# A change to a kernel

A Trainium2 kernel in raw Bass. Each change is traced through the code before it is run; then its result is given, and at the end why.

## The inputs

From the reference program:

~~~python
D_MODEL = 1024
BATCH = 1
SEQ = 256
DEPTH = 2
HEAD_DIM = 64
FOX_HEADS = 8
SB_HEADS = 8
DIFF_HEADS = 4
DIFF_VDIM = 2 * HEAD_DIM
FOX_WIDTH = FOX_HEADS * HEAD_DIM
SB_WIDTH = SB_HEADS * HEAD_DIM
DIFF_QK_WIDTH = DIFF_HEADS * 2 * HEAD_DIM
DIFF_V_WIDTH = DIFF_HEADS * DIFF_VDIM
BRANCH_WIDTH = 512
N_BRANCHES = 3
Q_BLOCK = 128
FFN_DIM = 3584
N_EXPERTS = 8
TOP_K = 2
RMS_EPS = 1e-6
ALIBI_MAX_BIAS = 8.0
N_DENSE = (DEPTH + 1) // 2
N_MOE = DEPTH // 2
SPLIT_SIZES = (FOX_WIDTH, FOX_WIDTH, FOX_WIDTH, FOX_HEADS,
               SB_WIDTH, SB_WIDTH, SB_WIDTH,
               DIFF_QK_WIDTH, DIFF_QK_WIDTH, DIFF_V_WIDTH,
               N_BRANCHES * D_MODEL)
IN_DIM = sum(SPLIT_SIZES)
kernel_name = 'hybrid_fox_stickbreak_diffattn_moe_block'
_drawn_inputs = setup_inputs
def setup_inputs(seed: int = 0) -> dict:
    key = jax.random.key(seed)
    ks = jax.random.split(key, 20)
    f32 = jnp.float32
    def nrm(k, shape, s):
        return jax.random.normal(k, shape, f32) * s
    return {
        'x': nrm(ks[0], (BATCH, SEQ, D_MODEL), 1.0),
        'c': nrm(ks[1], (BATCH, D_MODEL), 1.0),
        'w_ada': nrm(ks[2], (DEPTH, 2, D_MODEL, 3 * D_MODEL), D_MODEL ** -0.5),
        'b_ada': nrm(ks[3], (DEPTH, 2, 3 * D_MODEL), 0.01),
        'norm_g': 1.0 + nrm(ks[4], (DEPTH, 4, D_MODEL), 0.02),
        'w_in': nrm(ks[5], (DEPTH, D_MODEL, IN_DIM), D_MODEL ** -0.5),
        'fox_f_bias': 2.0 + nrm(ks[6], (DEPTH, FOX_HEADS), 0.5),
        'diff_lambda': nrm(ks[7], (DEPTH, 4, HEAD_DIM), 0.1),
        'diff_subln_g': 1.0 + nrm(ks[8], (DEPTH, DIFF_VDIM), 0.02),
        'w_branch': nrm(ks[9], (DEPTH, N_BRANCHES, BRANCH_WIDTH, D_MODEL), BRANCH_WIDTH ** -0.5),
        'w_out': nrm(ks[10], (DEPTH, D_MODEL, D_MODEL), D_MODEL ** -0.5),
        'ffn_w_gate': nrm(ks[11], (N_DENSE, D_MODEL, FFN_DIM), D_MODEL ** -0.5),
        'ffn_w_up': nrm(ks[12], (N_DENSE, D_MODEL, FFN_DIM), D_MODEL ** -0.5),
        'ffn_w_down': nrm(ks[13], (N_DENSE, FFN_DIM, D_MODEL), FFN_DIM ** -0.5),
        'moe_router': nrm(ks[14], (N_MOE, D_MODEL, N_EXPERTS), D_MODEL ** -0.5),
        'moe_w_gate': nrm(ks[15], (N_MOE, N_EXPERTS, D_MODEL, FFN_DIM), D_MODEL ** -0.5),
        'moe_w_up': nrm(ks[16], (N_MOE, N_EXPERTS, D_MODEL, FFN_DIM), D_MODEL ** -0.5),
        'moe_w_down': nrm(ks[17], (N_MOE, N_EXPERTS, FFN_DIM, D_MODEL), FFN_DIM ** -0.5),
    }
def setup_inputs(seed=0):
    import zlib
    import numpy as np
    out = dict(_drawn_inputs(seed))
    spreads = {}
    factors = {}
    for name, (base, spread) in spreads.items():
        noise = np.random.default_rng([zlib.crc32(name.encode()), seed]).standard_normal(out[name].shape)
        drawn = base * np.exp(spread * noise) if base else spread * noise
        out[name] = __import__('jax').numpy.asarray(drawn.astype(out[name].dtype))
    for name, factor in factors.items():
        out[name] = (out[name] * factor).astype(out[name].dtype)
    return out
~~~

## The kernel

This version passes the check below. Parts that the changes do not touch are left out, as marked.

~~~python
import math
from contextlib import ExitStack
import concourse.bass as bass
from concourse import mybir
F32 = mybir.dt.float32
F32R = mybir.dt.float32r
I32 = mybir.dt.int32
ACT = mybir.ActivationFunctionType
ALU = mybir.AluOpType
AX = mybir.AxisListType
P = 128
D = 1024
SEQ = 256
TILES = SEQ // P
KC = D // P
HEAD = 64
NE = 8
FFN = 3584
NB = 512
UC = 2
FB = FFN // NB
HALF = D // NB
# ... lines 23 to 36 left out
MIX_UNITS = 80
STEP_UNITS = 12
PASS_UNITS = STEP_UNITS * FB
MAX_OVER = 3
# ... lines 41 to 43 left out
FT = 4
MOE_ORDER = [("g", 0), ("u", 0), ("g", 1), ("u", 1), ("d", 0), ("g", 2), ("u", 2), ("d", 1), ("g", 3), ("u", 3),
             ("d", 2), ("d", 3)]
MOE_AT = {key: 4 * i for i, key in enumerate(MOE_ORDER)}
MOE_UNITS = 4 * len(MOE_ORDER)
# ... lines 49 to 55 left out
JOBS = [(kind, n, 0) for n in range(3) for kind in "qkv"]
# ... lines 57 to 110 left out
def build(nc, x, c, w_ada, b_ada, norm_g, w_in, fox_f_bias, diff_lambda, diff_subln_g, w_branch,
# ... lines 112 to 114 left out
    with ctx:
        def sb(name, shape, dt=F32, into=ctx):
            line = LINE if name in FED_TO_PE else ALIGN
            gap = -(-(-nc.sbuf_base // 32) * 32) % line
            if gap:
                into.enter_context(nc.sbuf_tensor(f"before_{name}", [P, gap // 4], F32))
            return into.enter_context(nc.sbuf_tensor(name, shape, dt))
        def sem(name):
            return ctx.enter_context(nc.semaphore(name))
        xs = sb("xs", [P, TILES, D])
# ... lines 125 to 142 left out
        diag = sb("diag", [P, TILES, P])
        full = sb("full", [P, 2, UC, SEQ])
        mod_gate = sb("mod_gate", [P, D])
        mod_junk = sb("mod_junk", [P, D])
# ... lines 147 to 150 left out
        ident = sb("ident", [P, P])
# ... lines 152 to 155 left out
        stat = sb("stat", [P, 16])
# ... lines 157 to 160 left out
        eps_col = sb("eps_col", [P, 1])
# ... lines 162 to 165 left out
        staged = sb("staged", [P, TILES, NB], into=mix)
# ... lines 167 to 203 left out
        gate_s = sb("gate_s", [P, TILES, NB], into=ffn_stack)
        act_s = sb("act_s", [P, TILES, NB], into=ffn_stack)
        ffn_stack.close()
        moe_stack = ExitStack()
# ... lines 208 to 210 left out
        xg_hi = sb("xg_hi", [P, KC, P], F32R, into=moe_stack)
        xg_lo = sb("xg_lo", [P, KC, P], F32R, into=moe_stack)
        xrow = sb("xrow", [P, D], into=moe_stack)
        e_act = sb("e_act", [P, WIDE], into=moe_stack)
        pick_rows = sb("pick_rows", [P, TILES, P], into=moe_stack)
        slots = sb("slots", [P, P], into=moe_stack)
        rt = sb("rt", [P, 20, TILES, NE], into=moe_stack)
        route = sb("route", [P, 2, TILES, NE], into=moe_stack)
        rank = sb("rank", [P, TILES, NE], into=moe_stack)
        index = sb("index", [P, NE], into=moe_stack)
# ... lines 221 to 226 stand in the diff
        e_out = ada_bias
# ... lines 228 to 234 stand in the diff
        raw_landed = [sem(f"raw_landed{i}") for i in range(RAW)]
        moe_landed = [sem(f"moe_landed{i}") for i in range(MOE_RAW)]
        hi_ready, lo_ready, unit_used = sem("hi_ready"), sem("lo_ready"), sem("unit_used")
        ada_landed = [sem(f"ada_landed{i}") for i in range(ADA)]
        ada_used, bias_landed, bias_used = sem("ada_used"), sem("bias_landed"), sem("bias_used")
        start_landed = [sem(f"start_landed{i}") for i in range(KC)]
        start_used, x_landed, c_landed = sem("start_used"), sem("x_landed"), sem("c_landed")
        small_landed, gpre_landed, gpost_landed = sem("small_landed"), sem("gpre_landed"), sem("gpost_landed")
        router_landed, consts_ready, mixconst_ready = sem("router_landed"), sem("consts_ready"), sem("mixconst_ready")
        mask_ready, c_ready = sem("mask_ready"), sem("c_ready")
        sums_bcast, gate_ready, scale_ready = sem("sums_bcast"), sem("gate_ready"), sem("scale_ready")
        rows_blank, xhat_ready, g_turned = sem("rows_blank"), sem("xhat_ready"), sem("g_turned")
        y_squared, y_scaled, y_summed = sem("y_squared"), sem("y_scaled"), sem("y_summed")
        rstd_ready, x_ready, diag_ready = sem("rstd_ready"), sem("x_ready"), sem("diag_ready")
        hT_filled, hT_half, hT_ready = sem("hT_filled"), sem("hT_half"), sem("hT_ready")
        job_read, merged_ready = sem("job_read"), sem("merged_ready")
        wff_half, wff_ready = sem("wff_half"), sem("wff_ready")
        fpre_ready, fsoft_ready, logf_ready = sem("fpre_ready"), sem("fsoft_ready"), sem("logf_ready")
        cumrows_ready, cummov_ready = sem("cumrows_ready"), sem("cummov_ready")
        scores_done, max_ready, exp_done, comb_done = (
            sem("scores_done"), sem("max_ready"), sem("exp_done"), sem("comb_done"))
        soft_ready, loga_ready = sem("soft_ready"), sem("loga_ready")
        t_filled, t_half, t_read = sem("t_filled"), sem("t_half"), sem("t_read")
        values_done, o_ready = sem("values_done"), sem("o_ready")
        mT_filled, mT_half, mT_ready = sem("mT_filled"), sem("mT_half"), sem("mT_ready")
        lam_a, lam_b = sem("lam_a"), sem("lam_b")
        dsum_ready, drstd_ready, dscaled = sem("dsum_ready"), sem("drstd_ready"), sem("dscaled")
        silu_done, act_done, ccur_ready = sem("silu_done"), sem("act_done"), sem("ccur_ready")
# ... lines 263 to 268 stand in the diff
        wr_half, wr_ready = sem("wr_half"), sem("wr_ready")
        router_done, wdiff_ready, wexp_ready, sel_ready = (
            sem("router_done"), sem("wdiff_ready"), sem("wexp_ready"), sem("sel_ready"))
        count_read, xg_modulated = sem("count_read"), sem("xg_modulated")
        full_by_act, full_by_dve = sem("full_by_act"), sem("full_by_dve")
        count_done, passes_ready, moeconst_ready = sem("count_done"), sem("passes_ready"), sem("moeconst_ready")
        rows_picked, xg_half, xg_ready, summed = sem("rows_picked"), sem("xg_half"), sem("xg_ready"), sem("summed")
        act_own, dve_own, pool_own, stored = sem("act_own"), sem("dve_own"), sem("pool_own"), sem("stored")
# ... lines 277 to 284 left out
        FFN_AT = [MIX_UNITS, 2 * MIX_UNITS + PASS_UNITS]
# ... lines 286 to 316 left out
        def unit_source(layer, i):
            j, c0, _, _ = UNITS[i]
            kind, n, col = JOBS[j]
# ... lines 320 to 330 left out
        def half_rows(tile, n0=0):
            return tile.rearrange("p (a n) -> p a n", a=HALF)
        def y_block(s, i, t):
            c = i if s % 2 else 1 - i
            return ps[:, 2 * c + t], slice(c * NB, (c + 1) * NB)
# ... lines 336 to 341 left out
        def y_units(s, i):
            return [MIX_UNITS, MIX_AT[1], FFN_AT[1]][s] - (2 if i == 0 else 0)
# ... lines 344 to 360 left out
        def _(sp):
# ... lines 362 to 448 left out
            def block_of(rows, b):
                rows = rows.rearrange("(b p) n -> b p n", p=P)
                return rows[b] if isinstance(b, int) else rows[bass.ds(b, 1)].rearrange("o p n -> (o p) n")
# ... lines 452 to 460 left out
            def moe(pas, e, begun=0):
                first = isinstance(pas, int) and pas == 0
                for i in range(begun, MOE_UNITS):
                    if first and i < MOE_RAW:
                        sp.wait_ge(lo_ready, FFN_AT[1])
# ... lines 466 to 470 left out
                    if i == 12 and not first:
                        sp.wait_ge(out_copied, pas)
                        sp.wait_ge(rows_zeroed, 16 * len(BLANK))
                        sp.dma_start(block_of(out_rows, pas - 1), e_out[:]).then_inc(out_stored, 16)
                    if i == 25:
# ... lines 476 to 478 left out
                        sp.dma_start(xrow[:], block_of(slot_rows, pas + 1)).then_inc(xrow_landed, 16)
                    if i == 38:
                        if not first:
                            sp.wait_ge(out_stored, pas * 16)
                        sp.sem_inc(out_free, 1)
            sp.dma_start(c_col[:], c.rearrange("b (p k) -> p (b k)", p=P)).then_inc(c_landed, 16)
            for k in range(KC):
                sp.dma_start(ada_start[:, k], ada_rows(0)[k][:, 0:2 * D].rearrange(
                    "p (a n) -> p a n", a=2)).then_inc(start_landed[k], 16)
                if k == 0:
                    sp.wait_ge(consts_ready, 1)
                    sp.wait_ge(rows_blank, 1)
                    for part, tile in enumerate((ada_bias, g_post)):
                        sp.dma_start(tile[0:1, :], b_ada[0, 0:1, part * D:(part + 1) * D]).then_inc(bias_landed, 16)
                elif k == 1:
                    sp.dma_start(xs[:], x.rearrange("b (t p) d -> p (b t) d", p=P)).then_inc(x_landed, 16)
# ... lines 495 to 499 left out
            sp.wait_ge(lo_ready, FFN_AT[1])
# ... lines 501 to 504 left out
            sp.wait_ge(gate_ready, 3)
            sp.dma_start(g_post[:], rows_of_g(1, 3)).then_inc(gpost_landed, 16)
            sp.wait_ge(y_squared, 12)
            moe(0, 0, MOE_RAW // 2)
            with sp.Fori(1, NE) as e:
                moe(e, e)
            sp.wait_ge(passes_ready, 1)
            passes = sp.value_load(expert_i[0:1, MAX_OVER:MAX_OVER + 1], min_val=NE, max_val=NE + MAX_OVER)
            for j in range(MAX_OVER):
# ... lines 514 to 522 stand in the diff
            sp.wait_ge(stored, 16 * TILES)
        @block.gpsimd
        def _(pool):
            own = Own(pool, pool_own)
            own(nc.gpsimd.memset(ada_bias[:], 0.0))
            own(nc.gpsimd.memset(ones[:], 1.0))
            own(nc.gpsimd.memset(eps_col[:], EPS))
            own(nc.gpsimd.memset(one_col[:], 1.0))
            own(nc.gpsimd.memset(ident[:], 0.0))
            own(nc.gpsimd.affine_select(out=ident[:], in_=ident[:], compare_op=ALU.not_equal, fill=1.0,
# ... lines 533 to 537 left out
            for layer in range(2):
                if layer:
                    pool.wait_ge(y_squared, 8)
# ... lines 541 to 567 left out
            pool.wait_ge(y_squared, 12)
# ... lines 569 to 571 left out
            own(nc.gpsimd.iota(rank[:], pattern=[[0, TILES], [-1, NE]], base=NE, channel_multiplier=0,
                               allow_small_or_imprecise_dtypes=True))
            nc.gpsimd.iota(index[:], pattern=[[1, NE]], base=0, channel_multiplier=0,
                           allow_small_or_imprecise_dtypes=True).then_inc(moeconst_ready, 1)
            def row_at(q, t):
                return bass.IndirectOffsetOnAxis(ap=row_i[:, q, t:t + 1], axis=0)
            pool.wait_ge(rows_zeroed, 16 * len(BLANK))
            pool.wait_ge(xhat_ready, 2)
            pool.wait_ge(row_ready, 1)
            for t in range(TILES):
# ... lines 582 to 588 stand in the diff
                                                 in_offset=row_at(q, t)).then_inc(back_landed[t], 16)
        @block.tensor
        def _(pe):
            mm = nc.tensor.matmul
            def unit(u, banks, stationary, c0, opens, closes):
                s = u[0] % SPLIT
                pe.wait_ge(lo_ready, place(u) + 1)
                for t, bank in enumerate(banks):
# ... lines 597 to 601 left out
                return last.then_inc(unit_used, 1)
# ... lines 603 to 624 left out
            def modulation(s):
# ... lines 626 to 634 left out
                if s:
                    bank = 6 if s == 2 else 4
                    on_zeros(bank, 4)
                    pe.wait_ge(x_ready, 2 * s - 1)
# ... lines 639 to 662 left out
            def mixer(layer):
# ... lines 664 to 748 left out
                def pair_scores(k):
# ... lines 750 to 761 left out
                    for half in range(2):
                        diag = banks[half].rearrange("p (a n) -> p a n", n=P)[:, 0::2]
# ... lines 764 to 800 left out
                for i, (j, c0, opens, closes) in enumerate(UNITS):
                    kind, n, col = JOBS[j]
# ... lines 803 to 863 left out
            def moe(pas):
                def group(kind, f, units=range(4)):
                    banks = {"g": [4] if f == FT - 1 else [4, 5], "u": [5] if f == FT - 1 else [6, 7], "d": [0, 1]}[kind]
                    for k in units:
# ... lines 868 to 870 left out
                        cols = len(banks) * NB
                        n = MOE_SIZE[i] // cols
                        for b, bank in enumerate(banks):
                            for c in range(n):
                                if kind != "d":
# ... lines 876 to 879 left out
                                    hi, lo = eT_hi[:, n * k + c], eT_lo[:, n * k + c]
                                at = slice(c * cols + b * NB, c * cols + (b + 1) * NB)
                                opens = k == 0 and c == 0 and (kind != "d" or f == 0)
                                closes = k == 3 and c == n - 1 and (kind != "d" or f == FT - 1)
# ... lines 884 to 889 stand in the diff
                    n, bank = (4, 5) if f == FT - 1 else (8, 6)
                    for k in range(n):
                        last = nc.tensor.transpose(ps[:, bank + k // 4, (k % 4) * P:(k % 4 + 1) * P],
                                                   e_act[:, k * P:(k + 1) * P], ident[:])
                    last.then_inc(aT_filled, 1)
                if isinstance(pas, int):
# ... lines 896 to 903 left out
                for f in (1, 2):
# ... lines 905 to 909 left out
                    group("u", f)
                    if f == 1:
                        if isinstance(pas, int):
                            pe.wait_ge(count_read, 1)
# ... lines 914 to 926 stand in the diff
                                               xrow[:, k * P:(k + 1) * P], ident[:])
                last.then_inc(xT_filled, 1)
                pe.wait_ge(aT_ready, moe_steps(3, pas))
                group("d", 2, (0, 1))
                turn(3)
# ... lines 932 to 937 stand in the diff
                    for t in range(TILES):
                        last = mm(ps[:, 6 + k // 4, (k % 4) * P:(k % 4 + 1) * P], xs[:, t, k * P:(k + 1) * P],
                                  pick_rows[:, t], start=t == 0, stop=t == TILES - 1)
                    if k % 4 == 3:
# ... lines 942 to 971 left out
            mm(ps[:, 1, 0:NE], tri_strict[:], chosen[0], start=True, stop=True)
            mm(ps[:, 1, NE:2 * NE], ones[:], chosen[0], start=True, stop=False)
            mm(ps[:, 1, NE:2 * NE], tri_strict[:], chosen[1], start=False, stop=True)
            mm(ps[:, 1, 2 * NE:3 * NE], ones[:], chosen[0], start=True, stop=False)
            mm(ps[:, 1, 2 * NE:3 * NE], ones[:], chosen[1], start=False, stop=True).then_inc(count_done, 1)
            on_zeros(4, 3)
            gather_first()
            moe(0)
            pe.wait_ge(passes_ready, 1)
# ... lines 981 to 986 stand in the diff
            go = nc.scalar.activation
            def split(u):
                const, step = u
                act.wait_ge(raw_landed[raw_slot(u)[0]], landings(u))
                if not (isinstance(step, int) and place(u) < SPLIT):
                    act.wait_ge(unit_used, place(u) - SPLIT + 1)
                go(w_hi[:, const % SPLIT], raw_slot(u)[1], ACT.Copy).then_inc(hi_ready, 1)
# ... lines 994 to 996 left out
                    split((done[0], 0))
                    done[0] += 1
            def use_silu():
                nc.scalar.preload_act_table_set("silu_and_others")
# ... lines 1001 to 1025 stand in the diff
                for t in range(TILES):
                    if s:
                        act.wait_ge(x_ready, 2 * (s - 1) + t + 1)
                    elif t == 0:
                        act.wait_ge(x_landed, 16)
                    own(go(mod_junk[:], xs[:, t], ACT.Square, accum_out=stat[:, 10 + t:11 + t]))
                    own(go(stat[:, 12 + t:13 + t], stat[:, 10 + t:11 + t], ACT.Ln, bias=eps_col[:, 0:1],
                           scale=1.0 / D))
                    go(stat[:, 14 + t:15 + t], stat[:, 12 + t:13 + t], ACT.Exp, scale=-0.5).then_inc(rstd_ready, 1)
# ... lines 1035 to 1037 left out
                for b in range(KC // UC):
# ... lines 1039 to 1048 left out
                    go(hT_hi[:, UC * b:UC * b + UC], full[:, b % 2], ACT.Copy).then_inc(hT_half, 1)
                    if s == 0 and b < 2:
                        split_to(2 + b)
                if s == 1:
                    act.wait_ge(router_landed, 16)
                    go(wr_split[:, :, 0], wr[:], ACT.Copy).then_inc(wr_half, 1)
                elif s == 3:
                    for t in range(TILES):
                        go(h[:, t], xs[:, t], ACT.Copy, scale=stat[:, 14 + t:15 + t]).then_inc(xhat_ready, 1)
                    for i in range(2):
                        first_block(i)
            def first_block(i):
                act.wait_ge(moe_landed[i], moe_landings(i, 0))
                go(moe_w(i)[0], moe_raw(i), ACT.Copy).then_inc(hi_ready, 1)
            def mixer(layer):
                heads0, uses0 = NH * layer, NT * layer
                base = MIX_AT[layer]
                def job_wait(j):
                    act.wait_ge(unit_used, base + JOB_END[j] + 1)
                def event(e):
                    what = e[1]
                    if what == "wff":
                        act.wait_ge(small_landed, 64 * (layer + 1))
                        go(wff_split[:, :, 0], wff[:], ACT.Copy).then_inc(wff_half, 1)
                    elif what == "consts":
# ... lines 1074 to 1077 left out
                        go(mask_r[:], maskf.rearrange("p (m k) -> p m k", m=2), ACT.Copy).then_inc(mask_ready, 1)
                    elif what == "logf":
# ... lines 1080 to 1082 left out
                        go(fgate[:, 2], fgate[:, 1], ACT.Ln, bias=one_col[:, 0:1]).then_inc(fsoft_ready, 1)
# ... lines 1084 to 1089 left out
                    elif what == "evac":
                        j = e[2]
                        kind, n, _ = JOBS[j]
# ... lines 1093 to 1112 left out
                    elif what == "exp":
# ... lines 1114 to 1123 left out
                        for m in range(2 if branch == DIFF else 1):
                            bank, buf = (4 + m, m) if branch == DIFF else (4 + k % 2, k % 2)
                            for b in range(TILES):
                                at = slice(b * P, b * P + (b + 1) * P)
                                col = 2 * m + b
                                last = go(probs[:, buf, at], ps[:, bank, at], ACT.Exp,
                                          bias=hstat[:, k % 4, col:col + 1],
                                          accum_out=hstat[:, k % 4, 4 + col:5 + col])
# ... lines 1132 to 1190 left out
            def moe(pas):
# ... lines 1192 to 1241 left out
                go(xg_hi[:], xg_full, ACT.Copy).then_inc(xg_half, 1)
                splits(46, 48)
            def result(n):
                act.wait_ge(unit_used, n * MOE_UNITS + FFN_AT[1])
                act.wait_ge(out_free, n)
                go(half_rows(e_out), ps[:, 0:2], ACT.Copy).then_inc(out_copied, 1)
# ... lines 1248 to 1269 left out
            go(rs[:, 5], rs[:, 4], ACT.Exp).then_inc(wexp_ready, 1)
            use_silu()
            for half in range(2):
# ... lines 1273 to 1280 left out
                go(by_chunk(xg_hi)[:, half], by_chunk(xg_full)[:, half], ACT.Copy).then_inc(xg_half, 1)
            moe(0)
            act.wait_ge(passes_ready, 1)
            passes = act.value_load(expert_i[0:1, MAX_OVER:MAX_OVER + 1], min_val=NE, max_val=NE + MAX_OVER)
# ... lines 1285 to 1292 stand in the diff
            tt, ts, stt = nc.vector.tensor_tensor, nc.vector.tensor_scalar, nc.vector.scalar_tensor_tensor
            copy = nc.vector.tensor_copy
            reduce = nc.vector.tensor_reduce
            def split(u):
                dve.wait_ge(hi_ready, place(u) + 1)
                tt(w_lo[:, u[0] % SPLIT], raw_slot(u)[1], w_hi[:, u[0] % SPLIT].bitcast(F32), ALU.subtract
# ... lines 1299 to 1304 left out
            def piece(p, s, part, c0, bias=None):
# ... lines 1306 to 1309 left out
                if bias is not None:
                    dve.wait_ge(bias_landed, 16 * (bias + 1))
# ... lines 1312 to 1315 left out
                if bias is not None:
                    dve.wait_ge(ada_used, p[0] + 1)
                    dve.sem_inc(bias_used, 1)
            def gate(s):
# ... lines 1320 to 1322 left out
                tt(half_rows(mod_gate), ps[:, bank:bank + 2], half_rows(g_post), ALU.mult).then_inc(gate_ready, 1)
            def scale(s):
                dve.wait_ge(sums_bcast, 1 + 2 * s)
                sums = ps[:, sums_bank(s), 0:2 * KC].rearrange("p (a k) -> p a k", a=2)
                stt(mod_col[:, 0], sums[:, 0], 1.0, g_col[:, :, s], ALU.add, ALU.mult).then_inc(scale_ready, 1)
# ... lines 1328 to 1350 stand in the diff
                    scale(s)
                dve.wait_ge(scale_ready, 2 * s + 2)
                for b in range(KC // UC):
                    if b % 2 == 0:
# ... lines 1355 to 1359 left out
                        dve.sem_inc(full_by_dve, 1)
                    dve.wait_ge(hT_half, 4 * s + b + 1)
                    tt(hT_lo[:, UC * b:UC * b + UC], full[:, b % 2], hT_hi[:, UC * b:UC * b + UC].bitcast(F32),
                       ALU.subtract).then_inc(hT_ready, 1)
                    if s == 0 and b < 2:
                        split_to(2 + b)
                if s == 1:
                    dve.wait_ge(wr_half, 1)
                    tt(wr_split[:, :, 1], wr[:], wr_split[:, :, 0].bitcast(F32), ALU.subtract).then_inc(wr_ready, 1)
            def modulated(out, rows, k):
                return ts(out, rows, mod_col[:, 0, k:k + 1], mod_col[:, 1, k:k + 1], ALU.mult, ALU.add)
            def diagonals(s):
                if s:
                    dve.wait_ge(x_ready, 2 * s)
                for t in range(TILES):
                    dve.wait_ge(rstd_ready, 4 * s + t + 1)
                    ts(diag[:, t], ident[:], stat[:, 14 + t:15 + t], None, ALU.mult).then_inc(diag_ready, 1)
            def mixer(layer):
                heads0, uses0 = NH * layer, NT * layer
                base = MIX_AT[layer]
                def event(e):
# ... lines 1381 to 1385 left out
                    elif what == "ff":
# ... lines 1387 to 1389 left out
                        tt(fgate[:, 0], fgate[:, 0], pre[:, 1], ALU.add).then_inc(fpre_ready, 1)
                        dve.wait_ge(fpre_ready, layer + 1)
                        dve.sem_inc(t_read, 1)
                    elif what == "lam":
# ... lines 1394 to 1398 left out
                        stt(fgate[:, 3], fgate[:, 0], 0.0, fgate[:, 2], ALU.min, ALU.subtract).then_inc(logf_ready, 1)
                    elif what == "cum":
# ... lines 1401 to 1406 left out
                        dve.sem_inc(cumrows_ready, 1)
# ... lines 1408 to 1515 left out
            def ffn(u0):
# ... lines 1517 to 1536 left out
                with dve.Fori(1, FB) as f:
# ... lines 1538 to 1540 left out
                    copy(c_cur[:], c_silu[:, bass.ds(f, 1)]).then_inc(ccur_ready, 1)
# ... lines 1542 to 1552 left out
            def moe_split(i, pas):
                whi, wlo = moe_w(i)
                dve.wait_ge(hi_ready, moe_place(i, pas) + 1)
                tt(wlo, moe_raw(i), whi.bitcast(F32), ALU.subtract).then_inc(lo_ready, 1)
            def moe(pas):
# ... lines 1558 to 1560 left out
                def product(f):
                    dve.wait_ge(silu_done, moe_steps(f, pas) + 1)
                    dve.wait_ge(unit_used, moe_place(MOE_AT["u", f] + 4, pas))
# ... lines 1564 to 1581 left out
                    splits(0, 11)
                    product(0)
                splits(11, 13)
                turned(0)
                splits(13, 19)
# ... lines 1587 to 1594 stand in the diff
                product(3)
                splits(43, 44)
                splits(44, 45)
                turned(3)
                splits(45, 47)
                dve.wait_ge(xg_half, pas + 3)
                tt(xg_lo[:], xg_full, xg_hi[:].bitcast(F32), ALU.subtract).then_inc(xg_ready, 1)
                splits(47, 48)
            def pick_first():
                for t in range(TILES):
# ... lines 1605 to 1610 stand in the diff
                own(copy(rt[:, 0], both[:, 0]))
                own(tt(rt[:, 0], rt[:, 0], both[:, 1], ALU.add))
                for a in range(2):
                    logits, equal, first, hot = rt[:, 5 * a], rt[:, 5 * a + 1], rt[:, 5 * a + 2], rt[:, 5 * a + 3]
                    own(reduce(rs[:, 2 * a], logits, AX.X, ALU.max))
                    own(tt(equal, logits, bc(rs[:, 2 * a]), ALU.is_equal))
                    own(tt(first, equal, rank[:], ALU.mult))
                    own(reduce(rs[:, 2 * a + 1], first, AX.X, ALU.max))
                    own(tt(hot, first, bc(rs[:, 2 * a + 1]), ALU.is_equal))
                    if a == 0:
                        own(stt(rt[:, 5], hot, FAR, logits, ALU.mult, ALU.add))
                tt(rs[:, 4], rs[:, 2], rs[:, 0], ALU.subtract).then_inc(wdiff_ready, 1)
                own(tt(route[:, 1], rt[:, 3], rt[:, 8], ALU.add))
                dve.sem_inc(sel_ready, 1)
# ... lines 1625 to 1633 left out
                dve.sem_inc(count_read, 1)
            def second_passes():
# ... lines 1636 to 1643 left out
                dve.sem_inc(passes_ready, 1)
            def rows_of_slots():
# ... lines 1646 to 1649 left out
                own(ts(over, route[:, 0], float(P), None, ALU.is_ge))
                own(stt(jump, rt[:, 11, 0], float(P), base, ALU.mult, ALU.subtract))
                own(ts(jump, jump, float(P * (NE - 2)), None, ALU.add))
                own(tt(over, over, bc(jump), ALU.mult))
                own(tt(rows, rows, over, ALU.add))
                for q in range(2):
                    own(tt(rt[:, 17 + q], rt[:, 3 + 5 * q], rows, ALU.mult))
                    own(reduce(row_f[:, q], rt[:, 17 + q], AX.X, ALU.add))
                copy(row_i[:], row_f[:]).then_inc(row_ready, 1)
# ... lines 1659 to 1668 stand in the diff
            dve.sem_inc(rows_blank, 1)
            dve.wait_ge(c_ready, 1)
            dve.wait_ge(consts_ready, 1)
            for k in range(KC):
# ... lines 1673 to 1675 left out
                for i, (part, row) in enumerate(((1, g_post), (0, ada_bias))):
                    if k:
                        dve.wait_ge(start_used, 2 * (k - 1) + i + 1)
                    stt(ada_sum[:, part], ada_start[:, k, part], c_silu[:, k:k + 1],
                        ada_sum[:, part] if k else row[:], ALU.mult, ALU.add).then_inc(start_used, 1)
                if k == 0:
                    dve.wait_ge(start_used, 2)
                    dve.sem_inc(bias_used, 2)
# ... lines 1684 to 1705 left out
            for half in range(2):
                if half == 0:
# ... lines 1708 to 1710 left out
                    dve.sem_inc(full_by_dve, 1)
                dve.wait_ge(xg_half, half + 1)
                tt(by_chunk(xg_lo)[:, half], by_chunk(xg_full)[:, half], by_chunk(xg_hi)[:, half].bitcast(F32),
                   ALU.subtract).then_inc(xg_ready, 1)
            for k in range(1, 6):
                moe_split(k, 0)
            gate(3)
            moe(0)
            passes = dve.value_load(expert_i[0:1, MAX_OVER:MAX_OVER + 1], min_val=NE, max_val=NE + MAX_OVER)
# ... lines 1720 to 1726 stand in the diff
def kernel(**inputs):
    import numpy as _np
    import concourse.bacc as _bacc
    from concourse import mybir as _mybir
# ... lines 1731 to 1743 left out
~~~

## The check

Each version is built for the chip and then run in the instruction-level simulator with its race detector on. The run must end, and the outputs must be finite and agree with the reference within bounds. A version can fail by a data race, a semaphore race, a deadlock, NaN or inf, wrong values, a read of memory that it has not written, or a refusal by the build. The simulator fills memory that was never written with NaN and refuses most reads of bytes that still belong to an earlier tile. The race detector takes semaphore waits and drains, with what follows from them, as order. Queue order serves between TensorE's matmuls and transposes, except in the row-tile case below; on another engine it does not order a compute instruction's write after an earlier compute instruction's read, whatever the distance. It also counts as data races, when nothing orders them, two engines on one PSUM bank and 32-partition quadrant, reads included; two matmuls from different row tiles of one tiling mode into one bank and quadrant; and two Pool instructions in which different Q7 cores both read or both write the same 16 partitions, the cores being counted from each operand's start partition. A wait on an engine's compute instruction covers its earlier compute instructions. Most reads of SBUF or PSUM bytes last written under another tensor's name are refused, padding included.

## Change 1, to the kernel above

~~~diff
--- before.py
+++ after.py
@@ -221,6 +221,7 @@
         rs = sb("rs", [P, 16, TILES], into=moe_stack)
         row_f = sb("row_f", [P, 2, TILES], into=moe_stack)
         row_i = sb("row_i", [P, 2, TILES], I32, into=moe_stack)
+        row_own = sb("row_own", [P, 2, TILES], into=moe_stack)
         expert_f = sb("expert_f", [P, 16], into=moe_stack)
         expert_i = sb("expert_i", [P, 16], I32, into=moe_stack)
         moe_stack.close()
@@ -228,7 +229,8 @@
         y_rows = ada_sum.rearrange("p (q t) n -> p q t n", q=2)
         slot_rows = nc.dram_tensor("slot_rows", [(NE + MAX_OVER + 1) * P, D], F32, kind="Internal").ap()
         out_rows = nc.dram_tensor("out_rows", [(NE + MAX_OVER) * P, D], F32, kind="Internal").ap()
-        BLANK = [(slot_rows, b) for b in range(NE + MAX_OVER + 1)] + [(out_rows, NE + j) for j in range(MAX_OVER)]
+        BLANK = ([(slot_rows, b) for b in range(NE + MAX_OVER + 1)]
+                 + [(out_rows, NE - 1 + j) for j in range(MAX_OVER + 1)])
         ps = ctx.enter_context(nc.psum_tensor("ps", [P, 8, NB], F32))
         psT = ps[:, 6]
         psO = ps[:, 7]
@@ -263,6 +265,9 @@
         aT_filled, aT_half, aT_ready = sem("aT_filled"), sem("aT_half"), sem("aT_ready")
         out_copied, out_stored, out_free, out_last = (
             sem("out_copied"), sem("out_stored"), sem("out_free"), sem("out_last"))
+        own_picked, own_turned, own_kept = sem("own_picked"), sem("own_turned"), sem("own_kept")
+        first_closed, last_copied, weighted = sem("first_closed"), sem("last_copied"), sem("weighted")
+        block_done, block_squared, block_scaled = sem("block_done"), sem("block_squared"), sem("block_scaled")
         rows_zeroed, rows_spread, xrow_landed = sem("rows_zeroed"), sem("rows_spread"), sem("xrow_landed")
         row_ready, xT_filled = sem("row_ready"), sem("xT_filled")
         back_landed = [sem(f"back_landed{t}") for t in range(TILES)]
@@ -514,9 +519,7 @@
                 with sp.If(passes > NE + j):
                     again = sp.value_load(expert_i[0:1, j:j + 1], min_val=0, max_val=NE - 1)
                     moe(NE + j, again)
-            sp.wait_ge(out_copied, passes)
-            sp.wait_ge(rows_zeroed, 16 * len(BLANK))
-            sp.dma_start(block_of(out_rows, passes - 1), e_out[:]).then_inc(out_last, 16)
+            sp.sem_inc(out_last, 1)
             for t in range(TILES):
                 sp.wait_ge(x_ready, 7 + t)
                 sp.dma_start(out[0, t * P:(t + 1) * P, :], xs[:, t]).then_inc(stored, 16)
@@ -582,7 +585,7 @@
                 for q in range(2):
                     nc.gpsimd.indirect_dma_start(out=slot_rows, out_offset=row_at(q, t), in_=h[:, t], in_offset=None
                                                  ).then_inc(rows_spread, 16)
-            pool.wait_ge(out_last, 16)
+            pool.wait_ge(out_last, 1)
             for t in range(TILES):
                 for q in range(2):
                     nc.gpsimd.indirect_dma_start(out=y_rows[:, q, t], out_offset=None, in_=out_rows,
@@ -884,6 +887,8 @@
                                 mm(ps[:, bank], hi, whi[:, at], start=opens, stop=False)
                                 mm(ps[:, bank], hi, wlo[:, at], start=False, stop=False)
                                 last = mm(ps[:, bank], lo, whi[:, at], start=False, stop=closes)
+                            if closes and kind == "d" and b == 0:
+                                last.then_inc(first_closed, 1)
                         last.then_inc(unit_used, 1)
                 def turn(f):
                     pe.wait_ge(act_done, moe_steps(f, pas) + 1)
@@ -914,13 +919,15 @@
                         else:
                             pe.wait_ge(out_copied, pas)
                     group("d", f - 1)
+                    if f == 2 and isinstance(pas, int):
+                        turn_own()
                 pe.wait_ge(silu_done, moe_steps(3, pas))
                 group("g", 3, (0, 1))
                 turn(2)
                 group("g", 3, (2, 3))
                 group("u", 3)
                 if isinstance(pas, int):
-                    pe.wait_ge(gate_ready, 4)
+                    pe.wait_ge(own_kept, 1)
                 pe.wait_ge(xrow_landed, pas * 16 + 16)
                 for k in range(KC):
                     last = nc.tensor.transpose(ps[:, 2 + k // 4, (k % 4) * P:(k % 4 + 1) * P],
@@ -932,6 +939,23 @@
                 group("d", 2, (2, 3))
                 pe.wait_ge(aT_ready, moe_steps(4, pas))
                 group("d", 3)
+            def turn_own():
+                pe.wait_ge(gate_ready, 4)
+                pe.wait_ge(own_picked, 1)
+                for t in range(TILES):
+                    mm(ps[:, 2, t * P:(t + 1) * P], pick_rows[:, t], ident[:], start=True, stop=False)
+                    last = mm(ps[:, 2, t * P:(t + 1) * P], diag[:, t], ident[:], start=False, stop=True)
+                last.then_inc(own_turned, 1)
+            def add_last(passes):
+                for t in range(TILES):
+                    pe.wait_ge(summed, t + 1)
+                    for b in range(HALF):
+                        mm(ps[:, 4 + 2 * t + b], ident[:], y_rows[:, 0, t, b * NB:(b + 1) * NB], start=True, stop=False)
+                for b in range(HALF):
+                    pe.wait_ge(last_copied, b + 1)
+                    for t in range(TILES):
+                        mm(ps[:, 4 + 2 * t + b], pick_rows[:, t], e_out[:, b * NB:(b + 1) * NB], start=False, stop=True
+                           ).then_inc(block_done, 1)
             def gather_first():
                 pe.wait_ge(rows_picked, 1)
                 for k in range(KC):
@@ -981,6 +1005,7 @@
             passes = pe.value_load(expert_i[0:1, MAX_OVER:MAX_OVER + 1], min_val=NE, max_val=NE + MAX_OVER)
             with pe.Fori(1, passes) as pas:
                 moe(pas)
+            add_last(passes)
         @block.scalar
         def _(act):
             own = Own(act, act_own)
@@ -1001,25 +1026,42 @@
             def use_exp_ln():
                 nc.scalar.preload_act_table_set("natural_log_exp_and_others")
             def close(s):
-                if s < 3:
-                    junk = gate_s if s == 1 else staged
-                    for i in range(HALF):
-                        act.wait_ge(unit_used, y_units(s, i))
-                        for t in range(TILES):
-                            if t:
-                                act.wait_ge(y_scaled, 4 * s + 2 * i + 1)
-                            go(junk[:, t] if i else half_rows(mod_junk)[:, t], y_block(s, i, t)[0], ACT.Square,
-                               accum_out=stat[:, 2 * i + t:2 * i + t + 1]).then_inc(y_squared, 1)
-                else:
+                junk = gate_s if s == 1 else staged
+                for i in range(HALF):
+                    act.wait_ge(unit_used, y_units(s, i))
                     for t in range(TILES):
-                        act.wait_ge(summed, t + 1)
-                        go(mod_junk[:], y_rows[:, 0, t], ACT.Square, accum_out=stat[:, 4 + t:5 + t]
-                           ).then_inc(y_squared, 1)
-                        act.wait_ge(y_squared, 4 * s + t + 1)
-                if s < 3:
-                    act.wait_ge(y_summed, s + 1)
+                        if t:
+                            act.wait_ge(y_scaled, 4 * s + 2 * i + 1)
+                        go(junk[:, t] if i else half_rows(mod_junk)[:, t], y_block(s, i, t)[0], ACT.Square,
+                           accum_out=stat[:, 2 * i + t:2 * i + t + 1]).then_inc(y_squared, 1)
+                act.wait_ge(y_summed, s + 1)
                 own(go(stat[:, 6:8], stat[:, 4:6], ACT.Ln, bias=eps_col[:, 0:1], scale=1.0 / D))
                 go(stat[:, 8:10], stat[:, 6:8], ACT.Exp, scale=-0.5).then_inc(rstd_ready, 2)
+            def weigh_rows():
+                for t in range(TILES):
+                    act.wait_ge(back_landed[t], 32)
+                    go(y_rows[:, 0, t], y_rows[:, 0, t], ACT.Copy, scale=rs[:, 7, t:t + 1]).then_inc(weighted, 1)
+            def last_result(passes):
+                act.wait_ge(out_free, passes)
+                act.wait_ge(first_closed, passes)
+                go(e_out[:, 0:NB], ps[:, 0], ACT.Copy).then_inc(last_copied, 1)
+                act.wait_ge(unit_used, passes * MOE_UNITS + FFN_AT[1])
+                go(e_out[:, NB:2 * NB], ps[:, 1], ACT.Copy).then_inc(last_copied, 1)
+            def last_close():
+                for t in range(TILES):
+                    for b in range(HALF):
+                        act.wait_ge(block_done, 2 * b + t + 1)
+                        if t == 1 and b == 0:
+                            act.wait_ge(block_scaled, 1)
+                        own(go(half_rows(mod_junk)[:, b], ps[:, 4 + 2 * t + b], ACT.Square,
+                               accum_out=stat[:, 2 * t + b:2 * t + b + 1]))
+                        act.sem_inc(block_squared, 1)
+                        if b == 0:
+                            own(go(stat[:, 4 + t:5 + t], stat[:, 2 * t:2 * t + 1], ACT.Identity,
+                                   bias=eps_col[:, 0:1], scale=1.0 / D))
+                    own(go(stat[:, 6 + t:7 + t], stat[:, 2 * t + 1:2 * t + 2], ACT.Ln, bias=stat[:, 4 + t:5 + t],
+                           scale=1.0 / D))
+                    go(stat[:, 8 + t:9 + t], stat[:, 6 + t:7 + t], ACT.Exp, scale=-0.5).then_inc(rstd_ready, 1)
             def modulated(out, rows, k):
                 return go(out, rows, ACT.Identity, bias=mod_col[:, 1, k:k + 1], scale=mod_col[:, 0, k:k + 1])
             def norm(s):
@@ -1285,8 +1327,9 @@
             with act.Fori(1, passes) as pas:
                 moe(pas)
             use_exp_ln()
-            result(passes)
-            close(3)
+            weigh_rows()
+            last_result(passes)
+            last_close()
         @block.vector
         def _(dve):
             own = Own(dve, dve_own)
@@ -1328,23 +1371,33 @@
                 copy(mod_col[:, 1], sums[:, 1]).then_inc(scale_ready, 1)
             def close(s):
                 dve.wait_ge(gate_ready, s + 1)
-                if s < 3:
-                    for i in range(HALF):
-                        dve.wait_ge(unit_used, y_units(s, i))
-                        for t in (1, 0):
-                            if t == 0:
-                                dve.wait_ge(y_squared, 4 * s + 2 * i + 1)
-                            y, cols = y_block(s, i, t)
-                            tt(h[:, t, cols], y, mod_gate[:, cols], ALU.mult).then_inc(y_scaled, 1)
-                    dve.wait_ge(y_squared, 4 * s + 4)
-                    tt(stat[:, 4:6], stat[:, 0:2], stat[:, 2:4], ALU.add).then_inc(y_summed, 1)
-                    dve.wait_ge(y_scaled, 4 * s + 4)
-                else:
-                    for t in range(TILES):
-                        own(tt(h[:, t], y_rows[:, 0, t], mod_gate[:], ALU.mult))
+                for i in range(HALF):
+                    dve.wait_ge(unit_used, y_units(s, i))
+                    for t in (1, 0):
+                        if t == 0:
+                            dve.wait_ge(y_squared, 4 * s + 2 * i + 1)
+                        y, cols = y_block(s, i, t)
+                        tt(h[:, t, cols], y, mod_gate[:, cols], ALU.mult).then_inc(y_scaled, 1)
+                dve.wait_ge(y_squared, 4 * s + 4)
+                tt(stat[:, 4:6], stat[:, 0:2], stat[:, 2:4], ALU.add).then_inc(y_summed, 1)
+                dve.wait_ge(y_scaled, 4 * s + 4)
                 dve.wait_ge(rstd_ready, 4 + 4 * s)
                 for t in range(TILES):
                     stt(xs[:, t], h[:, t], stat[:, 8 + t:9 + t], xs[:, t], ALU.mult, ALU.add).then_inc(x_ready, 1)
+            def last_close():
+                dve.wait_ge(gate_ready, 4)
+                def scaled(t, b):
+                    cols = slice(b * NB, (b + 1) * NB)
+                    own(tt(h[:, t, cols], ps[:, 4 + 2 * t + b], mod_gate[:, cols], ALU.mult))
+                dve.wait_ge(block_done, 2)
+                scaled(1, 0)
+                dve.sem_inc(block_scaled, 1)
+                for t, b, squared in ((0, 0, 1), (0, 1, 2), (1, 1, 4)):
+                    dve.wait_ge(block_squared, squared)
+                    scaled(t, b)
+                    if b == 1:
+                        dve.wait_ge(rstd_ready, 15 + t)
+                        stt(xs[:, t], h[:, t], stat[:, 8 + t:9 + t], xs[:, t], ALU.mult, ALU.add).then_inc(x_ready, 1)
             def norm(s):
                 if s:
                     diagonals(s)
@@ -1587,8 +1640,12 @@
                 product(1)
                 splits(19, 25)
                 turned(1)
+                if isinstance(pas, int):
+                    pick_own()
                 splits(25, 31)
                 product(2)
+                if isinstance(pas, int):
+                    keep_own()
                 splits(31, 37)
                 turned(2)
                 splits(37, 43)
@@ -1605,6 +1662,17 @@
                     last = ts(pick_rows[:, t], slots[:], route[:, 0, t, 0:1], rs[:, 9, t:t + 1],
                               ALU.is_equal, ALU.mult)
                 last.then_inc(rows_picked, 1)
+            def pick_own():
+                own(ts(expert_f[:, 8:9], expert_f[:, MAX_OVER:MAX_OVER + 1], float(P), -float(P), ALU.mult, ALU.add))
+                own(ts(row_own[:], row_f[:], expert_f[:, 8:9], None, ALU.subtract))
+                for q, tile in enumerate((pick_rows, diag)):
+                    for t in range(TILES):
+                        last = ts(tile[:, t], slots[:], row_own[:, q, t:t + 1], rs[:, 7 + q, t:t + 1],
+                                  ALU.is_equal, ALU.mult)
+                last.then_inc(own_picked, 1)
+            def keep_own():
+                dve.wait_ge(own_turned, 1)
+                copy(pick_rows[:], ps[:, 2, 0:TILES * P].rearrange("p (t k) -> p t k", t=TILES)).then_inc(own_kept, 1)
             def routing():
                 bc = lambda col: col.unsqueeze(2).to_broadcast([P, TILES, NE])
                 both = ps[:, 0:TILES, 0:2 * NE].rearrange("p t (a e) -> p a t e", a=2)
@@ -1659,10 +1727,9 @@
             def combine():
                 for t in range(TILES):
                     dve.wait_ge(back_landed[t], 32)
-                    own(ts(y_rows[:, 0, t], y_rows[:, 0, t], rs[:, 7, t:t + 1], None, ALU.mult))
+                    dve.wait_ge(weighted, t + 1)
                     stt(y_rows[:, 0, t], y_rows[:, 1, t], rs[:, 8, t:t + 1], y_rows[:, 0, t], ALU.mult, ALU.add
                         ).then_inc(summed, 1)
-                    dve.wait_ge(summed, t + 1)
             own(nc.vector.memset(g_post[:], 0.0))
             own(nc.vector.memset(g_pre[:], 0.0))
             own(nc.vector.memset(zero_r[:].bitcast(F32), 0.0))
@@ -1720,7 +1787,7 @@
             with dve.Fori(1, passes) as pas:
                 moe(pas)
             combine()
-            close(3)
+            last_close()
 _INS = ["x", "c", "w_ada", "b_ada", "norm_g", "w_in", "fox_f_bias", "diff_lambda", "diff_subln_g", "w_branch",
         "w_out", "ffn_w_gate", "ffn_w_up", "ffn_w_down", "moe_router", "moe_w_gate", "moe_w_up", "moe_w_down"]
 _OUTS = [((1, SEQ, D), "float32")]
~~~

### Trace

1. Hunks in order:
- `row_own` [P,2,2] F32 is added in `moe_stack`.
- `BLANK` grows from 12+3 to 12+4 blocks and now takes in `out_rows` block 7.
- Nine semaphores are added: `own_picked`, `own_turned`, `own_kept`, `first_closed`, `last_copied`, `weighted`, `block_done`, `block_squared`, `block_scaled`.
- SP no longer stores the last result; it adds 1 to `out_last`.
- Pool waits `out_last >= 1`.
- PE `group` adds to `first_closed` when bank 0's down sum closes.
- PE calls `turn_own()` after `group("d", 1)` in pass 0. The wait before the xrow transposes becomes `own_kept >= 1`.
- PE gains `turn_own` (bank 2) and `add_last` (banks 4 to 7).
- ACT: `close` loses its s==3 arm, and `weigh_rows`, `last_result` and `last_close` are added and called.
- DVE: `close` loses its s==3 arm and `last_close` is added.
- DVE `moe` calls `pick_own()` before `splits(25, 31)` and `keep_own()` after `product(2)`.
- `combine` waits on `weighted` in place of its own multiply.

2. `row_own` holds 16 bytes per partition, so growth is small. Its first write is `own(ts(row_own[:], row_f[:], ...))` in `pick_own`, before the reads there. `row_f` and `expert_f` column 3 are written in `rows_of_slots` and `second_passes`. Where these are called is left out.

3. Are the DRAM rows sound? `passes` is 8 to 11. Blocks 0 to passes-2 are stored at `i == 12` of the following pass. Block passes-1 (7 to 10) stays zero through `BLANK`. SP waits `rows_zeroed, 16 * len(BLANK)` = 256 before each store, so zeroing cannot land over a result. The issue of the zeroing DMAs is left out.

4. Does `sp.sem_inc(out_last, 1)` come after the stores have landed? In the last pass at `i == 38` SP waits `out_stored, pas * 16`. With passes = 8, pas = 7 gives 112, which is seven stores for blocks 0 to 6. That closes it. DMA semaphores count 16 per completed transfer, and here all have arrived.

5. Values of the own matrix: `expert_f[:, 8:9]` = 128*passes - 128, the base row of the last block. `pick_own` builds [token, slot] with weights in `pick_rows` (q=0) and `diag` (q=1). `turn_own` computes lhsT.T @ ident for both and sums them in bank 2, 128 columns per t, giving [slot, token]. `add_last` uses that as lhsT against `e_out` [slot, columns], giving [token, columns]. The algebra is right.

6. The order on PE in pass 0 needs counting. `MOE_AT` values: g0=0, u0=4, g1=8, u1=12, d0=16, g2=20, u2=24, d1=28, g3=32, u3=36, d2=40, d3=44. At f=2 PE reaches `group("u", 2)` (units 24 to 27), then `group("d", f - 1)` = d1 (units 28, 29, 30, 31), then `turn_own()`. So `own_turned` follows unit 31's matmuls in PE's program.

7. The order on DVE in pass 0: `turned(1)`, `pick_own()`, `splits(25, 31)`, `product(2)`, `keep_own()`, `splits(31, 37)`. As a half-open range, `splits(25, 31)` makes units 25 to 30. `product(2)` waits `unit_used` for `moe_place(MOE_AT["u", 2] + 4)`, that is 28 units, which PE can reach. `keep_own` then does `dve.wait_ge(own_turned, 1)`.

8. Question: has unit 31 been split by then? Its low part comes from `tt(wlo, moe_raw(i), whi..., ALU.subtract).then_inc(lo_ready, 1)` on DVE. The next call that makes it is `splits(31, 37)`, behind `keep_own`. PE's group multiplies by `wlo` of each unit: `mm(ps[:, bank], hi, wlo[:, at], ...)`. PE's wait on `lo_ready` stands in left-out lines 868-870, but the passing kernel needs one to order that read. Then PE waits in unit 31 for DVE, and DVE waits for `own_turned`, which PE raises only after unit 31.

9. Could `splits` run ahead of its arguments? Its body (lines 1558-1560) is left out. The printed calls tile 0 to 48 = `MOE_UNITS` exactly and end with `splits(47, 48)`. Before `moe(0)` DVE makes `moe_split(k, 0)` for k 1 to 5. SP loads `range(begun, MOE_UNITS)` per pass. A shift by one would, in the last pass, ask for a unit 48 that is never loaded. The other waits fit an exact range: `product(1)` needs 16 units and comes after 19 splits; `product(3)` needs 40 after 43; `turned(2)` needs unit 33 after 37; `turned(3)` needs 41 after 45. No printed line makes unit 31 early.

10. Does another engine break the cycle? ACT supplies `hi_ready` and writes no `lo_ready` in this phase. SP and Pool raise neither `lo_ready` nor `own_turned`. The `own_turned` increment stands on the last matmul of `turn_own` alone, in an in-order queue. The cycle stays.

11. Remaining places. `turn_own` takes `gate_ready, 4` before it writes bank 2, and `own_kept` holds the transposes into banks 2 and 3 until DVE has read bank 2. The local `diag` in `pair_scores` does not shadow the one in `turn_own`. The fp32 operands in `turn_own` and `add_last` match in dtype.

12. Tail: `block_done` counts t0b0=1, t1b0=2, t0b1=3, t1b1=4, matching ACT's `2 * b + t + 1`. Banks 4 and 5 are squared before DVE scales them. Bank 6 is scaled first, then squared after `block_scaled`. Bank 7 is scaled after `block_squared` 4. `rstd_ready` stands at 14 after four norms and three closes, so `15 + t` fits. `first_closed` rises once per pass, and `last_result` reads bank 0 while PE writes bank 1, a different bank.

13. Weighing: the tail reads as consistent, but it lies after pass 0. The first fault met is the cycle in pass 0, independent of timing: DVE at `keep_own` before unit 31's split, PE at unit 31 before `own_turned`. The forecast is a deadlock; the reservation is the unseen body of `splits`.

Verdict before the run: it deadlocks (chance of passing: 9 in 100).

### Result

The version deadlocked.

~~~text
DeadlockException: Deadlock detected!
simulate(): machine quiescent with 42 timeline(s) still parked — deadlock:
  core 0 I-10741: parked on SemWait { wait: SyncWait { sync_type: semaphore, id: 193, ant_name: Some("own_turned"), wait_mode: sem_ge_imm, wait_value: Some(1), wait_reg: None }, receive_overhead_ns: 7 }
  core 0 I-2071: parked on SemWait { wait: SyncWait { sync_type: semaphore, id: 191, ant_name: Some("out_last"), wait_mode: sem_ge_imm, wait_value: Some(1), wait_reg: None }, receive_overhead_ns: 8 }
  core 0 I-6305: parked on SemWait { wait: SyncWait { sync_type: semaphore, id: 113, ant_name: Some("lo_ready"), wait_mode: sem_ge_imm, wait_value: Some(276), wait_reg: None }, receive_overhead_ns: 29 }
[cut]
~~~

## Trying a fix

Step 8 found this cycle. The DVE is parked on `own_turned` at 1. PE is parked on `lo_ready` at 276, which is `FFN_AT[1]` 244 plus 32, so unit 31. The message is cut after three waits. `keep_own` must follow that split.

~~~diff
--- before.py
+++ after.py
@@ -1645,7 +1645,8 @@
                 splits(25, 31)
                 product(2)
+                splits(31, 32)
                 if isinstance(pas, int):
                     keep_own()
-                splits(31, 37)
+                splits(32, 37)
                 turned(2)
                 splits(37, 43)
~~~

`splits(31, 32)` gives PE its last unit before `turn_own`, so `own_turned` no longer depends on the waiting DVE. Units 32 to 36 still follow, before `turned(2)`, and none is split twice or dropped. The `hi_ready` waits behind VectorE's `splits` are asked for no later unit than 31 before the handshake. The remaining risk is the tail and `pick_own`, which the deadlock kept from being fully run; their counts and banks read as sound. Chance of passing: 82 in 100.

The patched version passed the check.

The pass confirms that the cycle is gone and that the tail's counts and banks hold in the simulator; the patched version was not run on a chip. The patch cures the fault: it splits unit 31 before `keep_own` and adds no wait. It gives up no part of the change; only the copy in `keep_own` comes one split later. The forecast's remark on these waits rests on the left-out body of `splits`. Its remark that the deadlock kept `pick_own` from being fully run was wrong: VectorE was parked in `keep_own`, which stands after `pick_own`, so `pick_own` had already run; what had not run was `turn_own`, the copy in `keep_own` and the tail.

## Why change 1 failed

The deciding rule comes from the code: each engine executes its waits in order, and here each increment stands behind the other engine's wait. Before the change VectorE waited for nothing that TensorE raised after unit 31 until that unit was split, and TensorE's wait before the xrow transposes was for `gate_ready`, raised before VectorE's `moe(0)`. A chip would hang too: the Trainium skill's page "Debugging Trainium Hangs" lists an unsatisfiable set of semaphore waits as a cause.

The trace in hindsight. The forecast of the trace was right. Step 8 decided it, and steps 6 and 7 supplied the unit numbers.

Steps 8 and 9 rested on left-out lines, the `lo_ready` wait in `group` and the body of `splits`. The deadlock bears both out. The waits, banks and counts checked in steps 11 and 12 were not settled by the first run; the patched version keeps the lines they cover and passed.

To carry over. When a wait is put between batches of work that one engine prepares for another, number the units on both sides and check that the consumer needs no unit of a later batch before it raises the awaited semaphore.
